# A change to a kernel

A Trainium2 kernel in Tile. Each change is traced through the code before it is run; then its result is given, and at the end why.

## The reference

~~~python
import numpy as np
def setup_inputs():
    batch, c_in, h, w, c_out, k = 16, 64, 64, 64, 64, 3
    return {
        "x": np.random.randn(batch, c_in, h, w).astype(np.float32),
        "weight": np.random.randn(c_out, c_in, k, k).astype(np.float32) * 0.1,
        "residual": np.random.randn(batch, c_out, h, w).astype(np.float32),
    }
def reference(x: np.ndarray, weight: np.ndarray, residual: np.ndarray) -> np.ndarray:
    batch, c_in, h, w = x.shape
    c_out, _, k, _ = weight.shape
    pad = k // 2
    x_pad = np.pad(x, ((0, 0), (0, 0), (pad, pad), (pad, pad)), mode='constant')
    output = np.zeros((batch, c_out, h, w), dtype=np.float32)
    for b in range(batch):
        for co in range(c_out):
            for ci in range(c_in):
                for kh in range(k):
                    for kw in range(k):
                        output[b, co] += weight[co, ci, kh, kw] * x_pad[b, ci, kh:kh+h, kw:kw+w]
    return (output + residual).astype(np.float32)
import numpy as _np_drawn
_drawn = setup_inputs
def setup_inputs():
    _np_drawn.random.seed(180759298)
    return _drawn()
~~~

## The kernel

This version passes the check below.

~~~python
import copy
from contextlib import ExitStack
import concourse.bass as bass
import concourse.tile as tile
from concourse import bass_utils, mybir
from concourse._compat import with_exitstack
FP32 = mybir.dt.float32
BF16 = mybir.dt.bfloat16
ADD = mybir.AluOpType.add
PE = mybir.EngineType.PE
@with_exitstack
def kernel_body(
    ctx: ExitStack,
    tc: tile.TileContext,
    x: bass.AP,
    weight: bass.AP,
    residual: bass.AP,
    out: bass.AP,
):
    nc = tc.nc
    B, C, H, W = x.shape
    CO = weight.shape[0]
    K = weight.shape[2]
    assert C == 64 and CO == 64 and K == 3 and H == 64 and W == 64 and B == 16
    NPIX = H * W
    NPAIR = B // 2
    J = H // 2
    JC = 8
    NCHUNK = J // JC
    NXR = 3
    NXP = 4
    NEARLY = 5
    res_bc = residual.rearrange("b c h w -> (b c) (h w)")
    out_bc = out.rearrange("b c h w -> (b c) (h w)")
    x_bc = x.rearrange("b c h w -> (b c) (h w)")
    w_flat = weight.rearrange("co ci kh kw -> co (ci kh kw)")
    pool = ctx.enter_context(tc.tile_pool(name="pool", bufs=1))
    psum = ctx.enter_context(tc.tile_pool(name="psum", bufs=1, space=bass.MemoryType.PSUM))
    ident = pool.tile([64, 64], FP32)
    ro = [pool.tile([128, NPIX], FP32, name=f"ro{p}") for p in range(NPAIR)]
    xr = [nc.alloc_sbuf_tensor(f"xr{i}", [128, NPIX], FP32) for i in range(NXR)]
    xp = [pool.tile([128, J + 1, W], BF16, name=f"xp{i}") for i in range(NXP)]
    wraw = nc.alloc_sbuf_tensor("wraw", [64, 576], FP32)
    wl = pool.tile([128, 2, 3, 2, 64], BF16)
    ps = [psum.tile([128, NCHUNK, JC, W], FP32, name=f"ps{i}") for i in range(2)]
    sem = lambda name: tc.alloc_semaphore(name)
    s_w = sem("s_w")
    s_x = [sem(f"s_x{i}") for i in range(NXR)]
    s_r = [sem(f"s_r{p}") for p in range(NPAIR)]
    s_out = sem("s_out")
    s_id = sem("s_id")
    s_wt = sem("s_wt")
    s_half = sem("s_half")
    s_pack = sem("s_pack")
    s_bank = sem("s_bank")
    s_conv = sem("s_conv")
    s_add = sem("s_add")
    def load_x(p):
        return nc.sync.dma_start(out=xr[p % NXR][:, :], in_=x_bc[128 * p : 128 * p + 128, :]).then_inc(s_x[p % NXR], 16)
    def load_ro(p):
        nc.sync.dma_start(out=ro[p][:, :], in_=res_bc[128 * p : 128 * p + 128, :]).then_inc(s_r[p], 16)
    def store(p):
        return nc.sync.dma_start(out=out_bc[128 * p : 128 * p + 128, :], in_=ro[p][:, :])
    def matmul(out_, lhsT, rhs, start, stop, ldweights):
        e = nc.tensor
        if ldweights:
            return e.matmul(out=out_, lhsT=lhsT, rhs=rhs, start=start, stop=stop, skip_group_check=True)
        return e.add_instruction(
            mybir.InstMatmult(
                name=nc.get_next_instruction_name(),
                engine=PE,
                ins=[e.lower_ap(rhs), e.lower_ap(lhsT)],
                outs=[e.lower_ap(out_)],
                start_tensor_calc=start,
                stop_tensor_calc=stop,
                tile_size=(128, 128),
                tile_position=(0, 0),
                bass_skip_group_check=True,
                ldweights=False,
            )
        )
    def to_the_front(dma):
        def fixed(ap):
            t = ap.bass_ap.tensor.name
            return mybir.PhysicalAccessPattern(
                ap=ap.ap, offset=ap.bass_ap.offset, dtype=ap.dtype, memref=t, memsetref=t + "_set", bass_ap=ap.bass_ap
            )
        front = nc.main_func.blocks[0].instructions
        here = nc.cur_bb.bb.instructions
        ins = here.pop()
        assert ins.name == dma.ins.name
        at = next(
            i for i, e in enumerate(front) if e.engine == mybir.EngineType.SP and isinstance(e, mybir.InstDrain)
        )
        front.insert(at, copy.replace(ins, ins=[fixed(a) for a in ins.ins], outs=[fixed(a) for a in ins.outs]))
    with tc.tile_critical(no_gpsimd_drain=True):
        for p in range(NPAIR):
            if p >= NXR:
                nc.sync.wait_ge(s_half, 2 * (p - NXR) + 3)
            i = load_x(p)
            if p == 0:
                to_the_front(i)
            load_ro(p)
        for p in range(NEARLY):
            nc.sync.wait_ge(s_add, 2 * p + 3)
            store(p).then_inc(s_out, 16)
        nc.gpsimd.memset(ident[:, :], 0.0).then_inc(s_id, 1)
        nc.gpsimd.wait_ge(s_id, 1)
        nc.gpsimd.affine_select(
            out=ident[:, :],
            in_=ident[:, :],
            compare_op=mybir.AluOpType.not_equal,
            fill=1.0,
            base=0,
            pattern=[[-1, 64]],
            channel_multiplier=1,
        ).then_inc(s_id, 1)
        for t in xp:
            nc.gpsimd.memset(t[0:64, 0, :], 0.0).then_inc(s_id, 1)
            nc.gpsimd.memset(t[64:128, J, :], 0.0).then_inc(s_id, 1)
        nc.gpsimd.memset(wl[0:64, 0, :, 1, :], 0.0).then_inc(s_id, 1)
        nc.gpsimd.memset(wl[64:128, 1, :, 0, :], 0.0).then_inc(s_id, 1)
        nc.scalar.dma_start(out=wraw[:, :], in_=w_flat[:, :]).then_inc(s_w, 16)
        for n in range(B):
            p, im = divmod(n, 2)
            hp = slice(64 * im, 64 * im + 64)
            x4 = xr[p % NXR].rearrange("q (j two w) -> q j two w", two=2, w=W)
            t = xp[n % NXP]
            if im == 0:
                nc.scalar.wait_ge(s_x[p % NXR], 16 * (p // NXR + 1))
            i = nc.scalar.copy(out=t[64:128, 0:J, :], in_=x4[hp, :, 0, :])
            i.then_inc(s_half, 1)
            if n >= NXP:
                i._wait_ge(s_conv, n - NXP + 1)
            nc.scalar.copy(out=t[0:64, 1 : J + 1, :], in_=x4[hp, :, 1, :]).then_inc(s_pack, 1)
        nc.vector.wait_ge(s_wt, 1)
        tpf = ps[0].rearrange("p c j w -> p (c j) w")
        blocks = ((0, 0, 0, 0), (1, 0, 0, 1), (1, 0, 1, 0), (0, 1, 0, 2), (0, 1, 1, 1), (1, 1, 1, 2))
        for half, d, par, kh in blocks:
            hp = slice(64 * half, 64 * half + 64)
            i = nc.vector.tensor_copy(out=wl[hp, d, :, par, :], in_=tpf[0:64, 3 * kh : 3 * kh + 3, :])
        i.then_inc(s_bank, 2)
        for n in range(B):
            p, im = divmod(n, 2)
            hp = slice(64 * im, 64 * im + 64)
            o4 = ro[p].rearrange("q (j two w) -> q j two w", two=2, w=W)
            psj = ps[n % 2].rearrange("q c j w -> q (c j) w")
            if im == 0:
                nc.vector.wait_ge(s_r[p], 16)
            for par in range(2):
                i = nc.vector.tensor_tensor(
                    out=o4[hp, :, par, :], in0=psj[64 * par : 64 * par + 64, :, :], in1=o4[hp, :, par, :], op=ADD
                )
                if par == 0:
                    i._wait_ge(s_conv, n + 1)
                i.then_inc(s_add if par == 0 or n == B - 1 else s_bank, 1)
        nc.tensor.wait_ge(s_id, 4 + 2 * NXP)
        nc.tensor.wait_ge(s_w, 16)
        wraw3 = wraw.rearrange("p (ci t) -> p ci t", t=9)
        for t in range(9):
            i = nc.tensor.transpose(out=ps[0][0:64, t // 8, t % 8, :], in_=wraw3[:, :, t], identity=ident[:, :])
        i.then_inc(s_wt, 1)
        with nc.Fori(0, B // NXP, 1, engines=[PE]):
            for n in range(NXP):
                nc.tensor.wait_ge(s_bank, 1).then_inc(s_bank, -1)
                nc.tensor.wait_ge(s_pack, 1).then_inc(s_pack, -1)
                order = [(1, 0), (1, 1), (0, 0), (0, 1), (2, 0), (2, 1)]
                for i, (kw, d) in enumerate(order):
                    xlo, xhi = max(0, 1 - kw), min(W, W + 1 - kw)
                    for c in range(NCHUNK):
                        j0 = JC * c
                        m = matmul(
                            ps[n % 2][:, c, :, xlo:xhi],
                            wl[:, d, kw, :, :].rearrange("q r c -> q (r c)"),
                            xp[n][:, j0 + d : j0 + d + JC, xlo + kw - 1 : xhi + kw - 1],
                            i == 0,
                            i == len(order) - 1,
                            c == 0,
                        )
                m.then_inc(s_conv, 1)
    for p in range(NEARLY, NPAIR):
        store(p)
    with tc.tile_critical(sync_engine=mybir.EngineType.Pool, no_gpsimd_drain=True):
        nc.gpsimd.wait_ge(s_out, 16 * NEARLY)
_INS = ['x', 'weight', 'residual']
_OUTS = [((16, 64, 64, 64), 'float32')]
def kernel(**inputs):
    import numpy as _np
    import concourse.bacc as _bacc
    import concourse.tile as _tile
    from concourse import mybir as _mybir
    from concourse.bass_utils import run_bass_kernel_spmd as _run
    nc = _bacc.Bacc("TRN2", target_bir_lowering=False, num_devices=1)
    arrays, args = {}, []
    for name in _INS:
        a = _np.ascontiguousarray(inputs[name])
        if a.dtype.kind in "iu":
            a = a.astype(_np.int64)
        arrays[f"in_{name}_dram"] = a
        args.append(nc.dram_tensor(f"in_{name}_dram", a.shape, _mybir.dt.from_np(a.dtype), kind="ExternalInput").ap())
    for i, (shape, dtype) in enumerate(_OUTS):
        dt = _mybir.dt.from_np(_np.dtype(dtype))
        args.append(nc.dram_tensor(f"out_{i}_dram", shape, dt, kind="ExternalOutput").ap())
    with _tile.TileContext(nc) as tc:
        kernel_body(tc, *args)
    r = _run(nc, [arrays], core_ids=[0])
    got = tuple(r.results[0][f"out_{i}_dram"] for i in range(len(_OUTS)))
    return got[0]
~~~

## The check

Each version is built for the chip and then run in the instruction-level simulator with its race detector on. The run must end, and the outputs must be finite and agree with the reference within bounds. A version can fail by a data race, a semaphore race, a deadlock, NaN or inf, wrong values, a read of memory that it has not written, or a refusal by the build. The simulator fills memory that was never written with NaN and refuses most reads of bytes that still belong to an earlier tile. Tile gives a tile its slot at its first write; tiles of one tag take their slots in the order in which the code first writes them, while other ready work may be reordered; a deadlock over slots is found when the kernel is built. The race detector takes semaphore waits and drains, with what follows from them, as order. Queue order serves between TensorE's matmuls and transposes, except in the row-tile case below; on another engine it does not order a compute instruction's write after an earlier compute instruction's read, whatever the distance. It also counts as data races, when nothing orders them, two engines on one PSUM bank and 32-partition quadrant, reads included; two matmuls from different row tiles of one tiling mode into one bank and quadrant; and two Pool instructions in which different Q7 cores both read or both write the same 16 partitions, the cores being counted from each operand's start partition. A wait on an engine's compute instruction covers its earlier compute instructions. Most reads of SBUF or PSUM bytes last written under another tensor's name are refused, padding included.

## Change 1, to the kernel above

~~~diff
--- before.py
+++ after.py
@@ -33,14 +33,14 @@
     res_bc = residual.rearrange("b c h w -> (b c) (h w)")
     out_bc = out.rearrange("b c h w -> (b c) (h w)")
     x_bc = x.rearrange("b c h w -> (b c) (h w)")
-    w_flat = weight.rearrange("co ci kh kw -> co (ci kh kw)")
+    w_rows = weight.rearrange("co (h ci) kh kw -> (co h) (ci kh kw)", h=2)
     pool = ctx.enter_context(tc.tile_pool(name="pool", bufs=1))
     psum = ctx.enter_context(tc.tile_pool(name="psum", bufs=1, space=bass.MemoryType.PSUM))
-    ident = pool.tile([64, 64], FP32)
+    ident = pool.tile([128, 128], FP32)
     ro = [pool.tile([128, NPIX], FP32, name=f"ro{p}") for p in range(NPAIR)]
     xr = [nc.alloc_sbuf_tensor(f"xr{i}", [128, NPIX], FP32) for i in range(NXR)]
     xp = [pool.tile([128, J + 1, W], BF16, name=f"xp{i}") for i in range(NXP)]
-    wraw = nc.alloc_sbuf_tensor("wraw", [64, 576], FP32)
+    wraw = nc.alloc_sbuf_tensor("wraw", [128, 288], FP32)
     wl = pool.tile([128, 2, 3, 2, 64], BF16)
     ps = [psum.tile([128, NCHUNK, JC, W], FP32, name=f"ps{i}") for i in range(2)]
     sem = lambda name: tc.alloc_semaphore(name)
@@ -55,8 +55,10 @@
     s_bank = sem("s_bank")
     s_conv = sem("s_conv")
     s_add = sem("s_add")
-    def load_x(p):
-        return nc.sync.dma_start(out=xr[p % NXR][:, :], in_=x_bc[128 * p : 128 * p + 128, :]).then_inc(s_x[p % NXR], 16)
+    def load_x(p, engine=nc.sync, cols=slice(0, NPIX)):
+        return engine.dma_start(out=xr[p % NXR][:, cols], in_=x_bc[128 * p : 128 * p + 128, cols]).then_inc(
+            s_x[p % NXR], 16
+        )
     def load_ro(p):
         nc.sync.dma_start(out=ro[p][:, :], in_=res_bc[128 * p : 128 * p + 128, :]).then_inc(s_r[p], 16)
     def store(p):
@@ -90,16 +92,22 @@
         ins = here.pop()
         assert ins.name == dma.ins.name
         at = next(
-            i for i, e in enumerate(front) if e.engine == mybir.EngineType.SP and isinstance(e, mybir.InstDrain)
+            i for i, e in enumerate(front) if e.engine == ins.engine and isinstance(e, mybir.InstDrain)
         )
         front.insert(at, copy.replace(ins, ins=[fixed(a) for a in ins.ins], outs=[fixed(a) for a in ins.outs]))
+    blocks = ((0, 0, 0, 0), (1, 0, 0, 1), (1, 0, 1, 0), (0, 1, 1, 1), (0, 1, 0, 2), (1, 1, 1, 2))
+    tp = ps[0].rearrange("p c j w -> p c (j w)")
+    def weight_block(h, half, d, par, kh):
+        at = 64 * half + 32 * h
+        return dict(out=wl[at : at + 32, d, :, par, :], in_=tp[0:32, kh, 0:384].rearrange("p (kw co h) -> p kw co h", kw=3, h=2)[:, :, :, h])
     with tc.tile_critical(no_gpsimd_drain=True):
         for p in range(NPAIR):
             if p >= NXR:
                 nc.sync.wait_ge(s_half, 2 * (p - NXR) + 3)
-            i = load_x(p)
             if p == 0:
-                to_the_front(i)
+                to_the_front(load_x(p, cols=slice(0, NPIX // 2)))
+            else:
+                load_x(p)
             load_ro(p)
         for p in range(NEARLY):
             nc.sync.wait_ge(s_add, 2 * p + 3)
@@ -112,34 +120,42 @@
             compare_op=mybir.AluOpType.not_equal,
             fill=1.0,
             base=0,
-            pattern=[[-1, 64]],
+            pattern=[[-1, 128]],
             channel_multiplier=1,
         ).then_inc(s_id, 1)
+        nc.gpsimd.wait_ge(s_id, 2)
         for t in xp:
             nc.gpsimd.memset(t[0:64, 0, :], 0.0).then_inc(s_id, 1)
             nc.gpsimd.memset(t[64:128, J, :], 0.0).then_inc(s_id, 1)
         nc.gpsimd.memset(wl[0:64, 0, :, 1, :], 0.0).then_inc(s_id, 1)
         nc.gpsimd.memset(wl[64:128, 1, :, 0, :], 0.0).then_inc(s_id, 1)
-        nc.scalar.dma_start(out=wraw[:, :], in_=w_flat[:, :]).then_inc(s_w, 16)
+        to_the_front(load_x(0, nc.scalar, slice(NPIX // 2, NPIX)))
+        nc.scalar.dma_start(out=wraw[:, :], in_=w_rows[:, :]).then_inc(s_w, 16)
         for n in range(B):
             p, im = divmod(n, 2)
             hp = slice(64 * im, 64 * im + 64)
             x4 = xr[p % NXR].rearrange("q (j two w) -> q j two w", two=2, w=W)
             t = xp[n % NXP]
             if im == 0:
-                nc.scalar.wait_ge(s_x[p % NXR], 16 * (p // NXR + 1))
+                nc.scalar.wait_ge(s_x[p % NXR], 16 * (p // NXR + 1 + (p % NXR == 0)))
             i = nc.scalar.copy(out=t[64:128, 0:J, :], in_=x4[hp, :, 0, :])
             i.then_inc(s_half, 1)
             if n >= NXP:
                 i._wait_ge(s_conv, n - NXP + 1)
             nc.scalar.copy(out=t[0:64, 1 : J + 1, :], in_=x4[hp, :, 1, :]).then_inc(s_pack, 1)
+            if n == 0:
+                nc.scalar.wait_ge(s_wt, 1)
+                for b in blocks[4:]:
+                    for h in range(2):
+                        i = nc.scalar.copy(**weight_block(h, *b))
+                i.then_inc(s_wt, 1)
         nc.vector.wait_ge(s_wt, 1)
-        tpf = ps[0].rearrange("p c j w -> p (c j) w")
-        blocks = ((0, 0, 0, 0), (1, 0, 0, 1), (1, 0, 1, 0), (0, 1, 0, 2), (0, 1, 1, 1), (1, 1, 1, 2))
-        for half, d, par, kh in blocks:
-            hp = slice(64 * half, 64 * half + 64)
-            i = nc.vector.tensor_copy(out=wl[hp, d, :, par, :], in_=tpf[0:64, 3 * kh : 3 * kh + 3, :])
-        i.then_inc(s_bank, 2)
+        for k, b in enumerate(blocks[:4]):
+            for h in range(2):
+                i = nc.vector.tensor_copy(**weight_block(h, *b))
+                if k == h == 0:
+                    i.then_inc(s_bank, 2)
+        i.then_inc(s_wt, 1)
         for n in range(B):
             p, im = divmod(n, 2)
             hp = slice(64 * im, 64 * im + 64)
@@ -158,8 +174,11 @@
         nc.tensor.wait_ge(s_w, 16)
         wraw3 = wraw.rearrange("p (ci t) -> p ci t", t=9)
         for t in range(9):
-            i = nc.tensor.transpose(out=ps[0][0:64, t // 8, t % 8, :], in_=wraw3[:, :, t], identity=ident[:, :])
+            i = nc.tensor.transpose(
+                out=tp[0:32, t // 3, 128 * (t % 3) : 128 * (t % 3) + 128], in_=wraw3[:, :, t], identity=ident[:, :]
+            )
         i.then_inc(s_wt, 1)
+        nc.tensor.wait_ge(s_wt, 3)
         with nc.Fori(0, B // NXP, 1, engines=[PE]):
             for n in range(NXP):
                 nc.tensor.wait_ge(s_bank, 1).then_inc(s_bank, -1)
~~~

### Trace

1. The hunks, in order.
- `w_rows` views the weight as [128, 288], row `2*co + h`. `ident` grows to [128,128] and `wraw` becomes [128,288].
- `load_x` gains `engine` and `cols`, still +16 on `s_x[p % NXR]`.
- `to_the_front` looks for the drain of `ins.engine`. `blocks` is reordered. `tp` is `ps[0]` as [128, 4, 512]. `weight_block` copies `tp[0:32, kh, 0:384]` to `wl[at:at+32]`.
- SP loads only columns 0:2048 of pair 0.
- `affine_select` pattern 128; new `gpsimd.wait_ge(s_id, 2)`.
- ScalarE loads columns 2048:4096 of pair 0, moved to the front. The `s_x` wait gains `(p % NXR == 0)`. After n=0 ScalarE waits `s_wt>=1`, copies `blocks[4:]` and increments `s_wt`.
- VectorE copies `blocks[:4]`. `s_bank += 2` moves to the first copy; the last copy increments `s_wt`.
- The transposes write `tp[0:32, t//3, 128*(t%3):+128]`; PE waits `s_wt>=3`.

2. Layout and values. Row `2*co+h` of `wraw` holds ci = 32h..32h+31 with 9 taps: 288 values. `wraw3[:, :, t]` is [128, 32], and its transpose is [32, 128], partition ci', column `2*co+h`. One `c` slice of `ps[0]` is 8×64 fp32 = 2 KiB, one bank. With t = 3*kh + kw, t=0 goes to bank 0 columns 0:128, t=4 to bank 1 columns 128:256, t=8 to bank 2 columns 256:384. The read `p (kw co h)` has index 128*kw + 2*co + h, which matches. The output partition is `64*half + 32*h + ci'`, that is ci within the half. The six tuples are the same set as before, so `wl` gets the same contents. Only columns 0:384 of partitions 0:32 are read, all written by the transposes.

3. Bank conflicts in the weight copies. The Trainium skill, page "PSUM — Partial Sum Buffer", states that two engines on one bank and quadrant collide, reads included. Both engines start after `s_wt>=1` and are not ordered with each other. Do they share a bank? VectorE has `blocks[:4]` with kh = 0, 1, 0, 1: banks 0 and 1. ScalarE has `(0,1,0,2)` and `(1,1,1,2)`: bank 2 only. The banks are disjoint. The increment on the last transpose orders both readers after all nine PE writes.

4. `wl` writers, as (half, d, par). VectorE: (0,0,0), (1,0,0), (1,0,1), (0,1,1). ScalarE: (0,1,0), (1,1,1). GpSimd: (0,0,1), (1,1,0). Eight distinct regions cover the tile. PE reads after `s_id` and `s_wt>=3`.

5. Operand legality. Output starts are 0, 32, 64, 96 with 32 partitions each, all quadrant starts. The input is a strided fp32 PSUM read, the output bf16 in SBUF. Each copy has one input. The transpose contracts over 128 partitions with a 128×128 identity and writes 128 fp32 columns inside one bank. All nine use the full 128 rows, so no two row tiles meet; the convolution matmuls follow behind `s_wt>=3`.

6. `s_wt`. PE makes it 1. ScalarE and VectorE each wait for 1 before their own increment, so only PE's increment can meet those waits. The value 3 needs all three increments. Can the two later increments pass the value while the other engine's wait for 1 is still pending? VectorE's increment to 2 is not ordered with ScalarE's wait, but it follows from PE's increment, so the order the wait gives is the same. Deadlock: ScalarE reaches its wait after two copies needing only `s_x[0]`; the `wraw` DMA is issued earlier; the transposes need only `s_id` and `s_w`. No cycle.

7. `s_bank`. The +2 now comes on the first VectorE copy. Does PE overwrite `ps[0]` while copies still read it? `nc.tensor.wait_ge(s_wt, 3)` stands before the loop and covers the last copy of both engines, with their earlier ones. The decrements come after that wait, so they are also ordered after the +2. Tokens: 2 at the start, then 15 from the adds of n=0..14, against 16 consumed, as before.

8. `s_id`. Increments: memset 1, `affine_select` 1, `2*NXP` = 8, `wl` 2: total 12 = `4 + 2*NXP`. The new wait for 2 is met only by `affine_select`. `ident` now spans all eight cores; the memset is ordered before it by the wait for 1 and the later memsets after it by the wait for 2.

9. `s_x[0]`. Pair 0 has two DMAs in flight on one semaphore. The Trainium skill, page "DMA: Bandwidth & Descriptors", warns that a partial count can then pass early. The wait at p=0 is 16×(0+1+1) = 32, the full sum of both, so both halves have landed. At p=3 the wait is 48, at p=6 it is 64. The load of p=3 is issued after `s_half>=3`, which follows ScalarE's wait for 32, so it cannot fill that count; p=6 follows `s_half>=9` likewise. Slot 1: p=1, 4, 7 wait 16, 32, 48. Slot 2: 16, 32. The halves write disjoint columns of `xr[0]`.

10. Reuse of `xr[0]`. `s_half>=3` is the first copy of n=2, which covers both copies of n=0 and n=1. The inserted weight copies do not touch `s_half` or `s_pack`, so the counts hold.

11. The moved ScalarE DMA. `here.pop()` takes the last instruction of the current block and asserts its name; the DMA has just been added, so the name matches. `next(...)` needs an `InstDrain` of the ScalarE engine in block 0. The code that builds block 0 is not printed, so whether that drain exists cannot be read here. Its operands are `xr[0]`, an `alloc_sbuf_tensor` with a fixed address, and DRAM, which `fixed` can express. It is the first ScalarE instruction of the section and has no wait to lose. `wraw`'s DMA stays inside the section.

12. Bits in PSUM. The first matmul into each bank of `ps[0]` has `start` true with kw=1, full width, on 128 partitions, so the transposed data are overwritten.

13. Space. `ident` grows 256 bytes per partition, `wraw` shrinks 1152; the total falls.

14. Weighing. No fault follows from the printed lines. The riskiest new access is ScalarE's read of `ps[0]` beside VectorE's; the reordered `blocks` close it, since `blocks[4:]` holds only kh=2, and `nc.tensor.wait_ge(s_wt, 3)` closes the overwrite. The open points are the unprinted drain and the shared counts on `s_x[0]` and `s_wt`. The version is expected to pass.

Verdict before the run: it passes the check (chance of passing: 69 in 100).

### Result

The version passed the check. It also gave the right result on a Trainium2 chip.

## Why change 1 passed

A near version failed with a data race:

~~~text
RaceCondition: Serialization hazard (Pool instruction with Q7 core 4 writing SBUF partitions 64-79 then Pool instruction with Q7 core 0 writing SBUF partitions 64-79): the earlier instruction is Pool instruction #7 and engine Pool is only synchronized with Pool instructions through #5 when the current instruction issues; two Q7 cores both reading, or both writing, the same 16 SBUF partitions at the same time can corrupt data and hang the Pool engine (seen on trn2 hardware). Make the Pool engine wait for the earlier instruction's completion before it issues the current one.
Earlier instruction:
[cut]
~~~

From that version to this one:

~~~diff
--- before.py
+++ after.py
@@ -96,9 +96,9 @@
         )
         front.insert(at, copy.replace(ins, ins=[fixed(a) for a in ins.ins], outs=[fixed(a) for a in ins.outs]))
-    blocks = ((0, 0, 0, 0), (1, 0, 0, 1), (1, 0, 1, 0), (0, 1, 0, 2), (0, 1, 1, 1), (1, 1, 1, 2))
-    tp = ps[0].rearrange("p c j w -> p (c j w)")[:, 0 : 9 * 128].rearrange("p (t co h) -> p t co h", co=64, h=2)
+    blocks = ((0, 0, 0, 0), (1, 0, 0, 1), (1, 0, 1, 0), (0, 1, 1, 1), (0, 1, 0, 2), (1, 1, 1, 2))
+    tp = ps[0].rearrange("p c j w -> p c (j w)")
     def weight_block(h, half, d, par, kh):
         at = 64 * half + 32 * h
-        return dict(out=wl[at : at + 32, d, :, par, :], in_=tp[0:32, 3 * kh : 3 * kh + 3, :, h])
+        return dict(out=wl[at : at + 32, d, :, par, :], in_=tp[0:32, kh, 0:384].rearrange("p (kw co h) -> p kw co h", kw=3, h=2)[:, :, :, h])
     with tc.tile_critical(no_gpsimd_drain=True):
         for p in range(NPAIR):
@@ -124,4 +124,5 @@
             channel_multiplier=1,
         ).then_inc(s_id, 1)
+        nc.gpsimd.wait_ge(s_id, 2)
         for t in xp:
             nc.gpsimd.memset(t[0:64, 0, :], 0.0).then_inc(s_id, 1)
@@ -145,10 +146,10 @@
             if n == 0:
                 nc.scalar.wait_ge(s_wt, 1)
-                for b in blocks[3:]:
+                for b in blocks[4:]:
                     for h in range(2):
                         i = nc.scalar.copy(**weight_block(h, *b))
                 i.then_inc(s_wt, 1)
         nc.vector.wait_ge(s_wt, 1)
-        for k, b in enumerate(blocks[:3]):
+        for k, b in enumerate(blocks[:4]):
             for h in range(2):
                 i = nc.vector.tensor_copy(**weight_block(h, *b))
@@ -173,8 +174,7 @@
         nc.tensor.wait_ge(s_w, 16)
         wraw3 = wraw.rearrange("p (ci t) -> p ci t", t=9)
-        tpf = ps[0].rearrange("p c j w -> p (c j w)")
         for t in range(9):
             i = nc.tensor.transpose(
-                out=tpf[0:32, 128 * t : 128 * t + 128], in_=wraw3[:, :, t], identity=ident[:, :]
+                out=tp[0:32, t // 3, 128 * (t % 3) : 128 * (t % 3) + 128], in_=wraw3[:, :, t], identity=ident[:, :]
             )
         i.then_inc(s_wt, 1)
~~~

The weak place is the Pool queue. `ident` now has 128 partitions, so `affine_select` writes partitions 64-79, and so does `nc.gpsimd.memset(t[64:128, J, :], 0.0)`, two Pool instructions later.

The deciding rule comes from the check and the message: two Pool instructions race when different Q7 cores, counted from each operand's start partition, both write the same 16 partitions unordered. `affine_select` starts at partition 0 and reaches 64-79 with core 4. The memset starts at 64 and reaches them with core 0. The tensors differ, but the rule goes by partitions.

The near version lacks `nc.gpsimd.wait_ge(s_id, 2)`. The message cuts the names, so #7 is likely `affine_select` and the current instruction likely that memset of `xp[0]`. With the wait, `s_id` reaches 2 only when `affine_select` completes, and all ten later memsets follow it. Among those, equal partitions always get equal cores. In the first kernel `ident` was [64, 64], so `affine_select` never touched 64-79.

The Trainium skill, page "GPSIMD Engine Reference", agrees that consecutive Pool instructions are no barrier between cores. The near version on a chip: not run.

The trace in hindsight. Step 8 decided it: `ident` spans all eight cores and the wait for 2 puts the later memsets behind `affine_select`. It did not name the pair on partitions 64-79, and step 14 ranked the PSUM reads as the riskiest access instead. 

Step 11 rested on left-out lines, the construction of block 0; the successful build shows that `next(...)` found a ScalarE drain. The pass also settles the other two open doubts for the race detector: the full count of 32 on `s_x[0]` (step 9) and the three increments of `s_wt` (step 6) were accepted.

To carry over. When a change widens a Pool instruction's operand to more partitions, number the Q7 cores from each operand's start partition for it and its Pool neighbours, whatever tensors they touch. Where two different cores write the same 16 partitions, check that a wait that covers the earlier instruction, or an explicit drain, stands between them.
